# A change to a kernel

A Trainium2 kernel in Tile. Each change is traced through the code before it is run; then its result is given, and at the end why.

## The inputs

From the reference program:

~~~python
D_MODEL = 1024
BATCH = 1
SEQ = 512
DEPTH = 2
CHUNK = 64
SB_HEADS = 4
SB_HEAD_DIM = 64
SB_BLOCK = 128
GDN_HEADS = 4
GDN_HEAD_DIM = 128
GDN_CONV = 4
SC_WIDTH = 256
SC_CONV = 3
D_FF = 2816
PLE_DIM = 256
LN_EPS = 1e-5
NORM_EPS = 1e-6
ALPHA = (2 * DEPTH) ** 0.25
BETA = (8 * DEPTH) ** -0.25
SB_WIDTH = SB_HEADS * SB_HEAD_DIM
GDN_WIDTH = GDN_HEADS * GDN_HEAD_DIM
MIX_WIDTH = SB_WIDTH + GDN_WIDTH + SC_WIDTH
OFF_SB = 3 * SB_WIDTH
OFF_GDN_QKV = OFF_SB + 3 * GDN_WIDTH
OFF_GDN_Z = OFF_GDN_QKV + GDN_WIDTH
OFF_GDN_A = OFF_GDN_Z + GDN_HEADS
OFF_GDN_B = OFF_GDN_A + GDN_HEADS
IN_COLS = OFF_GDN_B + 3 * SC_WIDTH
kernel_name = 'hybrid_streaming_encoder_block'
_drawn_inputs = setup_inputs
def setup_inputs(seed: int = 0) -> dict:
    key = jax.random.key(seed)
    ks = jax.random.split(key, 16)
    def nrm(k, shape, scale):
        return scale * jax.random.normal(k, shape, jnp.float32)
    dt = jnp.exp(jax.random.uniform(ks[9], (DEPTH, GDN_HEADS), jnp.float32,
                                    math.log(1e-3), math.log(1e-1)))
    return {
        'x': nrm(ks[0], (BATCH, SEQ, D_MODEL), 1.0),
        'p': nrm(ks[1], (DEPTH, BATCH, SEQ, PLE_DIM), 1.0),
        'ln_g': 1.0 + nrm(ks[2], (DEPTH, 4, D_MODEL), 0.02),
        'ln_b': nrm(ks[3], (DEPTH, 4, D_MODEL), 0.02),
        'ffn_w_in': nrm(ks[4], (DEPTH, 2, D_MODEL, 2 * D_FF), D_MODEL ** -0.5),
        'ffn_w_out': nrm(ks[5], (DEPTH, 2, D_FF, D_MODEL), BETA * D_FF ** -0.5),
        'mix_w_in': nrm(ks[6], (DEPTH, D_MODEL, IN_COLS), D_MODEL ** -0.5),
        'gdn_conv_w': nrm(ks[7], (DEPTH, GDN_CONV, 3 * GDN_WIDTH), GDN_CONV ** -0.5),
        'gdn_a_log': jnp.log(jax.random.uniform(ks[8], (DEPTH, GDN_HEADS), jnp.float32, 1.0, 16.0)),
        'gdn_dt_bias': jnp.log(jnp.expm1(dt)),
        'gdn_norm_w': 1.0 + nrm(ks[10], (DEPTH, GDN_HEAD_DIM), 0.02),
        'sc_conv_w': nrm(ks[11], (DEPTH, SC_CONV, SC_WIDTH), SC_CONV ** -0.5),
        'mix_w_out': nrm(ks[12], (DEPTH, MIX_WIDTH, D_MODEL), BETA * MIX_WIDTH ** -0.5),
        'ple_w_proj': nrm(ks[13], (DEPTH, PLE_DIM, D_MODEL), BETA * PLE_DIM ** -0.5),
        'ple_w_gate': nrm(ks[14], (DEPTH, D_MODEL, D_MODEL), D_MODEL ** -0.5),
        'ple_b_gate': nrm(ks[15], (DEPTH, D_MODEL), 0.02),
    }
def setup_inputs(seed=0):
    import zlib
    import numpy as np
    out = dict(_drawn_inputs(seed))
    spreads = {}
    factors = {'gdn_norm_w': 8.0, 'ple_b_gate': 8.0}
    for name, (base, spread) in spreads.items():
        noise = np.random.default_rng([zlib.crc32(name.encode()), seed]).standard_normal(out[name].shape)
        drawn = base * np.exp(spread * noise) if base else spread * noise
        out[name] = __import__('jax').numpy.asarray(drawn.astype(out[name].dtype))
    for name, factor in factors.items():
        out[name] = (out[name] * factor).astype(out[name].dtype)
    return out
~~~

## The kernel

This version passes the check below.

~~~python
import math
from contextlib import ExitStack
import concourse.bass as bass
import concourse.tile as tile
from concourse import mybir
from concourse.masks import make_identity
from concourse._compat import with_exitstack
F16 = mybir.dt.float16
F32 = mybir.dt.float32
BF16 = mybir.dt.bfloat16
AF = mybir.ActivationFunctionType
ALU = mybir.AluOpType
PSUM = bass.MemoryType.PSUM
NOSYNC = mybir.DependencyInfo(mybir.DependencyClass.NoSync, mybir.DependencyReason.SCHED_ONLY)
P = 128
D = 1024
KD = D // P
S = 512
NT = S // P
DFF = 2816
MF = DFF // P
DEPTH = 2
ALPHA = (2 * DEPTH) ** 0.25
LN_EPS = 1e-5
NORM_EPS = 1e-6
WS = 256.0
IWS = 1.0 / WS
class Block:
    def __init__(self, ctx, tc, ins, out):
        self.tc, self.nc, self.ins, self.out = tc, tc.nc, ins, out
        nc = self.nc
        pool = lambda name, **k: ctx.enter_context(tc.tile_pool(name=name, **k))
        self.const = pool("const", bufs=1)
        self.act = pool("act", bufs=1)
        self.rawp = pool("rawp", bufs=2)
        self.w1 = pool("w1", bufs=5)
        self.w2 = pool("w2", bufs=4)
        self.tmp = pool("tmp", bufs=6)
        self.small = pool("small", bufs=4)
        self.dram = pool("dram", bufs=2, space=bass.MemoryType.DRAM)
        self.psa = pool("psa", bufs=3, space=PSUM)
        self.psb = pool("psb", bufs=5, space=PSUM)
        self.pending = []
        self.constants()
    def bank(self, name, shape=(P, 512)):
        return self.psb.tile(list(shape), F32, name=name, tag="psb")
    def acc(self, name):
        return self.psa.tile([P, 512], F32, name=name, tag="psa")
    def t2(self, name, shape=(P, 512), dt=F32):
        return self.tmp.tile(list(shape), dt, name=name, tag="t2")
    def constants(self):
        nc, const = self.nc, self.const
        self.ident = const.tile([P, P], F32, name="ident")
        make_identity(nc, self.ident)
        self.mhalf = const.tile([P, 16], F32, name="mhalf")
        nc.gpsimd.memset(self.mhalf, -0.5)
        self.ones = const.tile([P, P], F32, name="ones")
        nc.gpsimd.memset(self.ones, 1.0)
        def select(t, pattern, op, base, mult, fill=0.0):
            nc.gpsimd.affine_select(
                t, t, pattern=pattern, compare_op=op, fill=fill, base=base, channel_multiplier=mult
            )
        self.uin = const.tile([P, 2, 64], F32, name="uin")
        nc.gpsimd.memset(self.uin, 1.0)
        select(self.uin, [[64, 2], [1, 64]], ALU.is_ge, 0, -1)
        select(self.uin, [[-64, 2], [0, 64]], ALU.is_ge, 0, 1)
        self.lst = const.tile([P, 2, 64], F32, name="lst")
        nc.gpsimd.memset(self.lst, 1.0)
        select(self.lst, [[-64, 2], [-1, 64]], ALU.is_gt, 0, 1)
        select(self.lst, [[64, 2], [0, 64]], ALU.is_ge, 63, -1)
        self.usw = const.tile([P, 2, 64], F32, name="usw")
        nc.vector.tensor_copy(self.usw[:, 0], self.uin[:, 1])
        nc.vector.tensor_copy(self.usw[:, 1], self.uin[:, 0])
        self.sel = const.tile([P, 2, P], F32, name="sel")
        nc.gpsimd.memset(self.sel, 0.0)
        for c in range(2):
            nc.gpsimd.memset(self.sel[64 * c : 64 * c + 64, c], 1.0)
        self.m1 = const.tile([P, 64], F32, name="m1")
        nc.vector.tensor_tensor(self.m1, self.uin[:, 0], self.uin[:, 1], op=ALU.add)
        self.m2 = const.tile([P, 64], F32, name="m2")
        nc.vector.tensor_tensor(self.m2, self.lst[:, 0], self.lst[:, 1], op=ALU.add)
        big = self.t2("masks", (P, 2, 4, 16))
        self.mask16 = const.tile([P, 64], F32, name="mask16")
        self.mask32 = const.tile([P, 64], F32, name="mask32")
        nc.gpsimd.memset(big, 1.0)
        select(big, [[-64, 2], [-16, 4], [0, 16]], ALU.is_ge, -16, 1)
        select(big, [[64, 2], [16, 4], [0, 16]], ALU.is_ge, 31, -1)
        nc.gpsimd.memset(big[:, :, 1::2], 0.0)
        nc.vector.tensor_tensor(
            self.mask16.rearrange("p (a b) -> p a b", b=16), big[:, 0], big[:, 1], op=ALU.add
        )
        big = self.t2("masks", (P, 2, 64))
        nc.gpsimd.memset(big, 1.0)
        select(big, [[-64, 2], [0, 64]], ALU.is_ge, -32, 1)
        select(big, [[64, 2], [0, 64]], ALU.is_ge, 63, -1)
        nc.gpsimd.memset(big[:, :, 32:], 0.0)
        nc.vector.tensor_tensor(self.mask32, big[:, 0], big[:, 1], op=ALU.add)
        self.id16 = const.tile([P, 16, 16], F32, name="id16")
        nc.gpsimd.memset(self.id16, 0.0)
        select(self.id16, [[1, 16], [-1, 16]], ALU.not_equal, 0, 0, fill=1.0)
        self.later = const.tile([P, P], BF16, name="later")
        nc.gpsimd.memset(self.later, 0.0)
        select(self.later, [[1, P]], ALU.is_gt, 0, -1, fill=-1e30)
        self.identb = const.tile([P, P], BF16, name="identb")
        nc.vector.tensor_copy(self.identb, self.ident)
        self.ntri = const.tile([P, P], F16, name="ntri")
        nc.gpsimd.memset(self.ntri, -1.0)
        select(self.ntri, [[-1, P]], ALU.is_ge, 0, 1)
        self.nones = const.tile([P, P], F16, name="nones")
        nc.gpsimd.memset(self.nones, -1.0)
    def split(self, w, raw):
        nc = self.nc
        for c in range(2):
            cs = slice(c * 1024, (c + 1) * 1024)
            nc.scalar.activation(w[:, 0, cs], raw[:, cs], AF.Copy, scale=WS)
            nc.vector.scalar_tensor_tensor(
                w[:, 1, cs], raw[:, cs], WS, w[:, 0, cs], op0=ALU.mult, op1=ALU.subtract
            )
    def load_cols(self, src, c0, pool=None):
        raw = self.rawp.tile([P, 2048], F32, name="raw", tag="raw")
        self.nc.sync.dma_start(
            raw.rearrange("p (k f) -> p k f", k=KD),
            src[:, c0 : c0 + 256].rearrange("(k p) f -> p k f", p=P),
        )
        w = (pool or self.w1).tile([P, 2, 2048], F16, name="w", tag="w")
        self.split(w, raw)
        return w.rearrange("p h (k f) -> p h k f", k=KD)
    def load_rows(self, src, k, pool=None):
        raw = self.rawp.tile([P, 2048], F32, name="raw", tag="raw")
        self.nc.sync.dma_start(
            raw.rearrange("p (k f) -> p k f", k=2),
            src[k * P : (k + 2) * P, :].rearrange("(k p) f -> p k f", p=P),
        )
        w = (pool or self.w2).tile([P, 2, 2048], F16, name="w", tag="w")
        self.split(w, raw)
        return w.rearrange("p h (k f) -> p h k f", k=2)
    def ln_consts(self, i, j, pool, tag=None, **k):
        g = pool.tile([P, D], F32, name="ln_gb", tag=tag or "ln_gb", **k)
        b = pool.tile([P, D], F32, name="ln_bb", tag=tag or "ln_bb", **k)
        self.nc.sync.dma_start(g, self.ins["ln_g"][i, j : j + 1, :].to_broadcast([P, D]))
        self.nc.sync.dma_start(b, self.ins["ln_b"][i, j : j + 1, :].to_broadcast([P, D]))
        return g, b
    def layer_norm(self, t, y, gb, last=False):
        nc = self.nc
        g, b = gb
        st = self.small.tile([P, 2, 6], F32, name="st")
        for h in range(2):
            nc.vector.bn_stats(st[:, h], y[:, h * 512 : (h + 1) * 512])
        mv = self.small.tile([P, 2], F32, name="mv")
        nc.vector.bn_aggr(mv, st.rearrange("p a b -> p (a b)"))
        rs = self.small.tile([P, 2], F32, name="rs")
        nc.vector.tensor_scalar(rs[:, 0:1], mv[:, 1:2], LN_EPS / ALPHA**2, None, op0=ALU.add)
        nc.gpsimd.tensor_tensor(rs[:, 1:2], rs[:, 0:1], self.mhalf[:, 0:1], op=ALU.pow)
        nc.vector.scalar_tensor_tensor(
            rs[:, 0:1], mv[:, 0:1], -1.0, rs[:, 1:2], op0=ALU.mult, op1=ALU.mult
        )
        for h in range(2):
            yh = y[:, h * 512 : (h + 1) * 512]
            nc.scalar.activation(yh, yh, AF.Identity, bias=rs[:, 0:1], scale=rs[:, 1:2])
            nc.vector.tensor_tensor(yh, yh, g[:, h * 512 : (h + 1) * 512], op=ALU.mult)
            nc.vector.tensor_tensor(yh, yh, b[:, h * 512 : (h + 1) * 512], op=ALU.add)
            if last:
                nc.sync.dma_start(
                    self.out[t * P : (t + 1) * P, h * 512 : (h + 1) * 512], yh
                )
            else:
                self.pending.append((self.xT, t, y, h))
    def flush(self):
        for p in self.pending:
            self.to_T(*p)
        self.pending = []
    def to_T(self, xT, t, y, h):
        nc = self.nc
        ps = self.bank("ps_t", (P, 4, P))
        for k in range(4):
            c = h * 512 + k * P
            nc.tensor.transpose(ps[:, k], y[:, c : c + P], self.ident)
        hi = xT[:, 0, 4 * h : 4 * h + 4, t * P : (t + 1) * P]
        lo = xT[:, 1, 4 * h : 4 * h + 4, t * P : (t + 1) * P]
        nc.scalar.activation(hi, ps, AF.Copy)
        nc.vector.tensor_tensor(lo, ps, hi, op=ALU.subtract)
    def mm3(self, ps, a, b, first, last):
        nc = self.nc
        nc.tensor.matmul(ps, a[0], b[0], start=first, stop=False)
        nc.tensor.matmul(ps, a[0], b[1], start=False, stop=False)
        nc.tensor.matmul(ps, a[1], b[0], start=False, stop=last)
    def ffn(self, i, f, j, last=False):
        nc = self.nc
        w_in, w_out = self.ins["ffn_w_in"][i, f], self.ins["ffn_w_out"][i, f]
        xT, x = self.xT, self.x
        self.xT = self.act.tile([P, 2, KD, S], F16, name="xT", tag="xT", bufs=2)
        groups = [(0, 8), (8, 16), (16, MF)]
        with self.tc.tile_pool(name="ffn", bufs=2, reuse_waits="tile") as pool:
            for gi, (m0, m1) in enumerate(groups):
                if gi == 1:
                    gb = self.ln_consts(i, j, pool, bufs=1)
                hT = pool.tile([P, 2, 8, S], F16, name="hT")
                for mp in range(m0, m1, 2):
                    ring = self.w2 if mp < 4 else self.w1
                    wg = self.load_cols(w_in, mp * P, ring)
                    wu = self.load_cols(w_in, DFF + mp * P, ring)
                    def project(ps, w, m, a, b):
                        for k in range(KD):
                            self.mm3(
                                ps[:, a:b],
                                [w[:, h, k, (m - mp) * P : (m - mp + 1) * P] for h in range(2)],
                                [xT[:, h, k, a:b] for h in range(2)], k == 0, k == KD - 1,
                            )
                    ahead = []
                    if mp == 0:
                        ahead = [(self.acc(n), w, m) for n, w, m in
                                 (("pg", wg, 0), ("pu", wu, 0), ("pg", wg, 1))]
                        for args in ahead:
                            project(*args, 0, 384)
                        self.flush()
                        for args in ahead:
                            project(*args, 384, 512)
                    for m in (mp, mp + 1):
                        ps = []
                        for name, w in (("pg", wg), ("pu", wu)):
                            if ahead:
                                ps.append(ahead.pop(0)[0])
                            else:
                                ps.append(self.acc(name))
                                project(ps[-1], w, m, 0, 512)
                        sg = self.t2("sg")
                        self.ffn_end = nc.scalar.activation(sg, ps[0], AF.Silu, scale=IWS)
                        nc.vector.scalar_tensor_tensor(
                            sg, ps[1], IWS, sg, op0=ALU.mult, op1=ALU.mult
                        )
                        hi, lo = hT[:, 0, m - m0], hT[:, 1, m - m0]
                        nc.scalar.activation(hi, sg, AF.Copy)
                        nc.vector.tensor_tensor(lo, sg, hi, op=ALU.subtract)
                wo = [self.load_rows(w_out, k) for k in range(m0, m1, 2)]
                for t in range(NT):
                    self.out_proj(t, hT, wo, m1 - m0, 0.5 * IWS / ALPHA)
                    self.flush()
                    if gi == len(groups) - 1:
                        self.layer_norm(t, x[:, t], gb, last)
    def out_proj(self, t, aT, wo, n, scale):
        for h in range(2):
            po = self.acc("po")
            for m in range(n):
                self.mm3(
                    po,
                    [aT[:, q, m, t * P : (t + 1) * P] for q in range(2)],
                    [wo[m // 2][:, q, m % 2, h * 512 : (h + 1) * 512] for q in range(2)],
                    m == 0,
                    m == n - 1,
                )
            xs = self.x[:, t, h * 512 : (h + 1) * 512]
            self.nc.vector.scalar_tensor_tensor(xs, po, scale, xs, op0=ALU.mult, op1=ALU.add)
    def ple(self, i, j, last=False):
        nc, ins, x, xT = self.nc, self.ins, self.x, self.xT
        self.xT = self.act.tile([P, 2, KD, S], F16, name="xT", tag="xT", bufs=2)
        with self.tc.tile_pool(name="ple", bufs=1, reuse_waits="tile") as pool:
            pr = [self.t2("pr", (P, 2, 256)) for _ in range(2)]
            for h in range(2):
                nc.sync.dma_start(
                    pr[h], ins["p"][i, 0, 256 * h : 256 * h + 256].rearrange("(t p) e -> p t e", p=P)
                )
            wg = [self.load_rows(ins["ple_w_gate"][i], k, self.w1) for k in range(0, KD, 2)]
            wp = self.load_rows(ins["ple_w_proj"][i], 0, self.w1)
            bg = pool.tile([P, D], F32, name="bg")
            nc.sync.dma_start(bg, ins["ple_b_gate"][i : i + 1, :].to_broadcast([P, D]))
            gb = self.ln_consts(i, j, pool)
            pT = pool.tile([P, 2, 2, S], F16, name="pT")
            for t in range(NT):
                ts = slice(t * P, (t + 1) * P)
                pgs = [self.acc("pgate") for _ in range(2)]
                for h in range(2):
                    hs = slice(h * 512, (h + 1) * 512)
                    for m in range(KD):
                        self.mm3(
                            pgs[h], [xT[:, q, m, ts] for q in range(2)],
                            [wg[m // 2][:, q, m % 2, hs] for q in range(2)], m == 0, m == KD - 1,
                        )
                if t == 0:
                    for c in range(2):
                        ps = self.bank("ps_p", (P, NT, P))
                        for tt in range(NT):
                            nc.tensor.transpose(
                                ps[:, tt], pr[tt // 2][:, tt % 2, c * P : (c + 1) * P], self.ident
                            )
                        hi = pT[:, 0, c].rearrange("p (t q) -> p t q", t=NT)
                        nc.scalar.activation(hi, ps, AF.Copy)
                        nc.vector.tensor_tensor(
                            pT[:, 1, c].rearrange("p (t q) -> p t q", t=NT), ps, hi,
                            op=ALU.subtract,
                        )
                self.flush()
                for h in range(2):
                    hs = slice(h * 512, (h + 1) * 512)
                    gt = self.t2("gate")
                    nc.vector.scalar_tensor_tensor(
                        gt, pgs[h], IWS, bg[:, hs], op0=ALU.mult, op1=ALU.add
                    )
                    nc.scalar.activation(gt, gt, AF.Sigmoid)
                    pp = self.acc("pp")
                    for m in range(2):
                        self.mm3(
                            pp, [pT[:, q, m, ts] for q in range(2)],
                            [wp[:, q, m, hs] for q in range(2)], m == 0, m == 1,
                        )
                    nc.vector.scalar_tensor_tensor(
                        gt, pp, IWS / ALPHA, gt, op0=ALU.mult, op1=ALU.mult
                    )
                    nc.vector.tensor_tensor(x[:, t, hs], x[:, t, hs], gt, op=ALU.add)
                self.layer_norm(t, x[:, t], gb, last)
    def mix(self, i, j, last=False):
        with self.tc.tile_pool(name="mix", bufs=1, reuse_waits="tile") as pool:
            self.mix_body(i, j, last, pool)
    def after(self, later, earlier):
        self.tc.add_manual_dep(later.ins, earlier.ins.name, NOSYNC, reason="activation tables")
    def silu(self, out, a, scale=1.0):
        self.after(self.nc.scalar.activation(out, a, AF.Silu, scale=scale), self.sb_end)
    def proj_T(self, w, xT, c, name):
        ps = self.acc(name)
        for k in range(KD):
            self.mm3(
                ps, [w[:, h, k, c * P : (c + 1) * P] for h in range(2)],
                [xT[:, h, k] for h in range(2)], k == 0, k == KD - 1,
            )
        return ps
    def mix_body(self, i, j, last, pool):
        nc, ins, xT, x = self.nc, self.ins, self.xT, self.x
        sm = self.small
        w_in = ins["mix_w_in"][i]
        H, C, G16 = 4, 64, NT * 4
        OFF_Q, OFF_K, OFF_V, OFF_Z, OFF_AB, OFF_SC = 768, 1280, 1792, 2304, 2816, 2824
        rows = sm.tile([55, P], F32, name="rows", bufs=1)
        nc.sync.dma_start(rows[0:48], ins["gdn_conv_w"][i].rearrange("t (c p) -> (t c) p", p=P))
        nc.sync.dma_start(rows[48:54], ins["sc_conv_w"][i].rearrange("t (c p) -> (t c) p", p=P))
        nc.sync.dma_start(rows[54:55], ins["gdn_norm_w"][i : i + 1, :])
        hd = sm.tile([P, 2, H], F32, name="hd", bufs=1)
        nc.sync.dma_start(hd[:, 0], ins["gdn_a_log"][i : i + 1, :].to_broadcast([P, H]))
        nc.sync.dma_start(hd[:, 1], ins["gdn_dt_bias"][i : i + 1, :].to_broadcast([P, H]))
        rab = sm.tile([P, KD, 8], F32, name="rab", bufs=1)
        nc.sync.dma_start(rab, w_in[:, OFF_AB : OFF_AB + 8].rearrange("(k p) f -> p k f", p=P))
        wab = sm.tile([P, 2, KD, 8], F16, name="wab", bufs=1)
        nc.scalar.activation(wab[:, 0], rab, AF.Copy, scale=WS)
        nc.vector.scalar_tensor_tensor(
            wab[:, 1], rab, WS, wab[:, 0], op0=ALU.mult, op1=ALU.subtract
        )
        wsv = self.load_cols(w_in, 512)
        ps = self.bank("ps_rows", (P, 64))
        nc.tensor.transpose(ps[:, :55], rows, self.ident[:55, :55])
        cw = pool.tile([P, 64], F32, name="cw")
        nc.vector.tensor_scalar(cw[:, 0:48], ps[:, 0:48], IWS, None, op0=ALU.mult)
        nc.vector.tensor_copy(cw[:, 48:55], ps[:, 48:55])
        nega = pool.tile([P, H], F32, name="nega")
        tables = nc.scalar.preload_act_table_set("natural_log_exp_and_others")
        self.after(tables, self.ffn_end)
        self.after(nc.scalar.activation(nega, hd[:, 0], AF.Exp), tables)
        nc.vector.tensor_scalar(nega, nega, -1.0, None, op0=ALU.mult)
        sbv = pool.tile([P, NT, 256], F32, name="sbv")
        ab = pool.tile([P, NT, 8], F32, name="ab")
        for t in range(NT):
            if t == 3:
                self.flush()
            ts = slice(t * P, (t + 1) * P)
            pab = self.bank("pab", (P, 8))
            for k in range(KD):
                self.mm3(pab, [xT[:, h, k, ts] for h in range(2)],
                         [wab[:, h, k] for h in range(2)], k == 0, k == KD - 1)
            nc.vector.tensor_scalar(ab[:, t], pab, IWS, None, op0=ALU.mult)
            pv = self.acc("pv")
            for k in range(KD):
                self.mm3(pv[:, :256], [xT[:, h, k, ts] for h in range(2)],
                         [wsv[:, h, k] for h in range(2)], k == 0, k == KD - 1)
            nc.scalar.activation(sbv[:, t], pv[:, :256], AF.Copy, scale=IWS)
        g = pool.tile([P, NT, H], F32, name="g")
        beta = pool.tile([P, NT, H], F32, name="beta")
        sp = sm.tile([P, NT, H], F32, name="spa")
        nc.vector.tensor_tensor(
            g, ab[:, :, 0:4], hd[:, 1:2].to_broadcast([P, NT, H]), op=ALU.add
        )
        nc.scalar.activation(sp, g, AF.Abs)
        nc.scalar.activation(sp, sp, AF.Exp, scale=-1.0)
        nc.scalar.activation(sp, sp, AF.Ln, bias=1.0)
        nc.vector.scalar_tensor_tensor(g, g, 0.0, sp, op0=ALU.max, op1=ALU.add)
        nc.vector.tensor_tensor(
            g, g, nega.rearrange("p (a h) -> p a h", a=1).to_broadcast([P, NT, H]), op=ALU.mult
        )
        nc.scalar.activation(beta, ab[:, :, 4:8], AF.Exp, scale=-1.0)
        nc.vector.tensor_scalar(beta, beta, 1.0, None, op0=ALU.add)
        nc.vector.reciprocal(beta, beta)
        g16 = g.rearrange("p t h -> p (t h)")
        b16 = beta.rearrange("p t h -> p (t h)")
        pe = self.bank("pe", (P, 5, G16))
        nc.tensor.matmul(pe[:, 0], self.uin, g16, start=True, stop=True)
        nc.tensor.matmul(pe[:, 1], self.usw, g16, start=True, stop=True)
        nc.tensor.matmul(pe[:, 2], self.lst, g16, start=True, stop=True)
        for c in range(2):
            nc.tensor.matmul(pe[:, 3 + c], self.sel[:, c], g16, start=True, stop=True)
        eg = pool.tile([P, 5, G16], F32, name="eg")
        nc.scalar.activation(eg, pe, AF.Exp)
        E = pool.tile([P, G16, C], F32, name="E")
        ET = pool.tile([P, G16, C], F32, name="ET")
        for dst, tri, m in ((E, self.uin, self.m2), (ET, self.lst, self.m1)):
            gm = [self.t2("gm", (P, 8, C)) for _ in range(2)]
            for a in range(2):
                a8 = slice(8 * a, 8 * a + 8)
                nc.vector.tensor_tensor(
                    gm[a], g16[:, a8].rearrange("p (a b) -> p a b", b=1).to_broadcast([P, 8, C]),
                    m.rearrange("p (a b) -> p a b", a=1).to_broadcast([P, 8, C]), op=ALU.mult,
                )
                pl = self.bank("pl", (P, 8, C))
                nc.tensor.matmul(pl, tri, gm[a], start=True, stop=True)
                nc.scalar.activation(dst[:, a8], pl, AF.Exp)
                nc.vector.tensor_tensor(
                    dst[:, a8], dst[:, a8],
                    m.rearrange("p (a b) -> p a b", a=1).to_broadcast([P, 8, C]), op=ALU.mult,
                )
        sbq = pool.tile([P, 2, S], F32, name="sbq", tag="m4", bufs=2)
        sbk = pool.tile([P, 2, S], F32, name="sbk", tag="m4", bufs=2)
        for dst, c0, sc in ((sbq, 0, 0.125 * IWS), (sbk, 256, IWS)):
            w = self.load_cols(w_in, c0)
            for e in range(2):
                nc.scalar.activation(dst[:, e], self.proj_T(w, xT, e, "psb"), AF.Copy, scale=sc)
        mT = self.act.tile([P, 2, KD, S], F16, name="mT", tag="xT", bufs=2)
        hlb = pool.tile([P, 4, 2, 512], F16, name="hl", tag="tu")
        pav, hls = [None] * 2, [[None] * NT for _ in range(H)]
        for n_u, (h, kts) in enumerate(((0, (2, 3)), (0, (1,)), (1, (2, 3)), (0, (0,)), (1, (1,)), (2, (2, 3)),
                       (1, (0,)), (2, (1,)), (3, (2, 3)), (2, (0,)), (3, (1,)), (3, (0,)))):
            hp, e = divmod(h, 2)
            es = slice(64 * e, 64 * e + 64)
            off = {k: 256 * (k == 3) for k in kts}
            n = 512 if kts == (0,) else 384
            zb = self.bank("zb")[:, :n]
            zt = {k: zb[:, off[k] : off[k] + S - k * P] for k in kts}
            for k in kts:
                nc.tensor.matmul(
                    zt[k], sbk[es, hp, k * P : (k + 1) * P], sbq[es, hp, k * P :],
                    start=k == kts[0], stop=False, skip_group_check=True,
                )
                nc.tensor.matmul(
                    zt[k][:, :P], self.identb, self.later, start=False, stop=False,
                    skip_group_check=True,
                )
            l = self.t2("sp")[:, :n]
            nc.vector.tensor_scalar(l, zb, 40.0, None, op0=ALU.min)
            nc.scalar.activation(l, l, AF.Exp)
            nc.scalar.activation(l, l, AF.Ln, bias=1.0)
            nc.vector.tensor_tensor(l, zb, l, op=ALU.max)
            pair = hlb[:, n_u % 4]
            nc.scalar.activation(pair[:, 0, :n], l, AF.Copy)
            nc.vector.tensor_tensor(pair[:, 1, :n], l, pair[:, 0, :n], op=ALU.subtract)
            for k in kts:
                hls[h][k] = pair[:, :, off[k] : off[k] + S - k * P]
            for k in reversed(kts):
                for k2 in range(NT - 1, k - 1, -1):
                    lhs = self.ntri if k2 == k else self.nones
                    for q in range(2):
                        nc.tensor.matmul(
                            zt[k][:, (k2 - k) * P :], lhs, hls[h][k2][:, q], start=False,
                            stop=k2 == k and q == 1, skip_group_check=True,
                        )
            at = self.t2("att")[:, :n]
            self.sb_end = nc.scalar.activation(at, zb, AF.Exp)
            if e == 0 and kts[0] == 2:
                pav[hp] = self.bank("pav")
            for k in kts:
                a0 = at[:, off[k] : off[k] + S - k * P]
                nc.tensor.matmul(
                    pav[hp][es, k * P :], sbv[:, k, 64 * h : 64 * h + 64], a0,
                    start=k == 2, stop=k == 0, skip_group_check=True,
                )
            if e == 1 and kts == (0,):
                nc.scalar.activation(mT[:, 0, hp], pav[hp], AF.Copy)
                nc.vector.tensor_tensor(mT[:, 1, hp], pav[hp], mT[:, 0, hp], op=ALU.subtract)
        kq2 = [
            self.w2.tile([P, 2, NT, 4, C], F32, name="kq", tag="w") for _ in range(2)
        ]
        kq = [kq2[h // 2][:, h % 2] for h in range(H)]
        bv = self.w2.tile([P, NT, H, P], F32, name="bv", tag="w")
        kdec = self.w2.tile([P, NT, H, P], F32, name="kdec", tag="w")
        ssk = pool.tile([P, NT, H], F32, name="ssk")
        rk = pool.tile([P, 4, NT, H], F32, name="rk")
        def conv(ps, c):
            a = pool.tile([P, S], F32, name="conv", tag="cv", bufs=8)
            w = lambda tap: cw[:, tap * 12 + c : tap * 12 + c + 1]
            nc.scalar.activation(a, ps, AF.Copy, scale=w(3))
            for tap in (2, 1, 0):
                d = 3 - tap
                nc.vector.scalar_tensor_tensor(
                    a[:, d:], ps[:, : S - d], w(tap), a[:, d:], op0=ALU.mult, op1=ALU.add
                )
            return a
        def bc(cols, n=P):
            m = cols.shape[-1]
            return cols.rearrange("p (m a) -> p m a", a=1).to_broadcast([P, m, n])
        for hp in range(2):
            w = self.load_cols(w_in, OFF_K + 256 * hp)
            for e in range(2):
                h = 2 * hp + e
                a = conv(self.proj_T(w, xT, e, "pk"), 4 + h)
                self.silu(a, a)
                nc.vector.tensor_copy(
                    kq[h][:, :, 0::3, :], a.rearrange("p (t s c) -> p t s c", t=NT, s=2)
                )
                pt = self.bank("pkt", (P, NT, P))
                for t in range(NT):
                    nc.tensor.transpose(pt[:, t], a[:, t * P : (t + 1) * P], self.ident)
                sq = self.t2("sq", (P, NT, P))
                nc.scalar.activation(sq, pt, AF.Square)
                nc.vector.tensor_reduce(
                    ssk[:, :, h], sq, axis=mybir.AxisListType.X, op=ALU.add
                )
                nc.vector.tensor_tensor(
                    kdec[:, :, h], pt, bc(eg[:, 2].rearrange("p (t h) -> p t h", h=H)[:, :, h]),
                    op=ALU.mult,
                )
        nc.vector.tensor_scalar(ssk, ssk, NORM_EPS, None, op0=ALU.add)
        nc.gpsimd.tensor_tensor(
            rk[:, 0], ssk, self.mhalf.rearrange("p (t h) -> p t h", h=H), op=ALU.pow
        )
        nc.vector.tensor_tensor(rk[:, 1], rk[:, 0], beta, op=ALU.mult)
        nc.vector.scalar_tensor_tensor(
            rk[:, 2], rk[:, 0], -1.0, rk[:, 1], op0=ALU.mult, op1=ALU.mult
        )
        nc.vector.tensor_tensor(
            rk[:, 3], rk[:, 2], eg[:, 0].rearrange("p (t h) -> p t h", h=H), op=ALU.mult
        )
        cneg = rk[:, 3].rearrange("p t h -> p (t h)")
        nb2 = rk[:, 2].rearrange("p t h -> p (t h)")
        M = E
        for a in range(2):
            a8 = slice(8 * a, 8 * a + 8)
            pm = self.bank("pm", (P, 2, H, C))
            for t in range(2):
                for h in range(H):
                    for c in range(2):
                        ks = kq[h][:, 2 * a + t, 3 * c]
                        nc.tensor.matmul(
                            pm[64 * c : 64 * c + 64, t, h], ks, ks, start=True, stop=True
                        )
            nc.vector.tensor_tensor(M[:, a8], M[:, a8], bc(nb2[:, a8], C), op=ALU.mult)
            nc.vector.tensor_tensor(
                M[:, a8], M[:, a8], pm.rearrange("p t h c -> p (t h) c"), op=ALU.mult
            )
        dm = self.dram.tile([8, 16, 16, 16], F32, name="dm")
        for b in range(8):
            nc.sync.dma_start(
                dm[b].rearrange("g r j -> r g j"),
                M[16 * b : 16 * b + 16, :, 16 * (b % 4) : 16 * (b % 4) + 16],
            )
        mb = self.t2("mb", (P, 16, 16))
        nc.sync.dma_start(mb, dm.rearrange("b g r j -> (b g) r j"))
        X = pool.tile([P, 2, 16, 16], F32, name="X")
        pr = self.t2("prod", (P, 16, 16))
        nc.vector.tensor_copy(X[:, 0], self.id16)
        for r in range(1, 16):
            nc.vector.tensor_tensor(
                pr[:, :r, :r], mb[:, r : r + 1, :r].to_broadcast([P, r, r]),
                X[:, 0, :r, :r].rearrange("p j c -> p c j"), op=ALU.mult,
            )
            nc.vector.tensor_reduce(
                X[:, 0, r, :r], pr[:, :r, :r], axis=mybir.AxisListType.X, op=ALU.add
            )
        nc.vector.tensor_copy(X[:, 1], X[:, 0].rearrange("p i j -> p j i"))
        dx = self.dram.tile([8, 2, 16, 16, 16], F32, name="dx")
        for u in range(2):
            nc.sync.dma_start(dx[:, u].rearrange("b g r j -> b g (r j)"), X[:, u])
        TU = pool.tile([P, 2, G16, C], F32, name="TU", tag="tu")
        nc.gpsimd.memset(TU, 0.0)
        for b in range(8):
            nc.sync.dma_start(
                TU[16 * b : 16 * b + 16, :, :, 16 * (b % 4) : 16 * (b % 4) + 16].rearrange(
                    "r u g j -> r (u g) j"
                ),
                dx[b].rearrange("u g r j -> r (u g) j"),
            )
        T, U = ([TU[:, u, 8 * a : 8 * a + 8] for a in range(2)] for u in range(2))
        Ms = pool.tile([P, G16, C], F32, name="Ms", tag="m4", bufs=2)
        nc.gpsimd.tensor_tensor(
            Ms, M, self.mask16.rearrange("p (a b) -> p a b", a=1).to_broadcast([P, G16, C]),
            op=ALU.mult,
        )
        nc.gpsimd.tensor_tensor(
            M, M, self.mask32.rearrange("p (a b) -> p a b", a=1).to_broadcast([P, G16, C]),
            op=ALU.mult,
        )
        def blocks(lhs, rhs, name):
            ps = self.bank(name, (P, 8, C))
            for n in range(8):
                for c in range(2):
                    cs = slice(64 * c, 64 * c + 64)
                    nc.tensor.matmul(
                        ps[cs, n], lhs[cs, n], rhs[cs, n], start=True, stop=True
                    )
            return ps
        Q = pool.tile([P, G16, C], F32, name="Q", tag="m4", bufs=2)
        for step, Mx in enumerate((Ms, M)):
            for a in range(2):
                a8 = slice(8 * a, 8 * a + 8)
                nc.scalar.activation(Q[:, a8], blocks(Mx[:, a8], U[a], "pq"), AF.Copy)
                pu = blocks(T[a], Q[:, a8], "pu")
                if step == 0:
                    pt = blocks(Q[:, a8], T[a], "ptt")
                nc.vector.tensor_tensor(U[a], U[a], pu, op=ALU.add)
                if step == 0:
                    nc.vector.tensor_tensor(T[a], T[a], pt, op=ALU.add)
        for hp in range(2):
            w = self.load_cols(w_in, OFF_V + 256 * hp)
            for e in range(2):
                h = 2 * hp + e
                a = conv(self.proj_T(w, xT, e, "pvv"), 8 + h)
                self.silu(a, a)
                pt = self.bank("pvt", (P, NT, P))
                for t in range(NT):
                    nc.tensor.transpose(pt[:, t], a[:, t * P : (t + 1) * P], self.ident)
                nc.vector.tensor_tensor(bv[:, :, h], pt, bc(rk[:, 1, :, h]), op=ALU.mult)
        pss = self.bank("pss", (P, H, NT))
        for hp in range(2):
            w = self.load_cols(w_in, OFF_Q + 256 * hp)
            for e in range(2):
                h = 2 * hp + e
                a = conv(self.proj_T(w, xT, e, "pqq"), h)
                self.silu(kq[h][:, :, 1:3, :], a.rearrange("p (t s c) -> p t s c", t=NT, s=2))
                sq = self.t2("sqq", (P, NT, 2, C))
                for s in range(2):
                    nc.scalar.activation(sq[:, :, s], kq[h][:, :, 2 - s], AF.Square)
                for t in range(NT):
                    nc.tensor.matmul(
                        pss[:, h, t : t + 1], sq[:, t], self.ones[:, 0:1], start=True, stop=True
                    )
        rq = pool.tile([P, 2, H, NT], F32, name="rq")
        nc.vector.tensor_scalar(rq[:, 1], pss, NORM_EPS, None, op0=ALU.add)
        nc.gpsimd.tensor_tensor(
            rq[:, 0], rq[:, 1], self.mhalf.rearrange("p (t h) -> p t h", h=H), op=ALU.pow
        )
        nc.vector.tensor_tensor(rq[:, 1], rq[:, 0], rq[:, 0], op=ALU.mult)
        QK = ET
        for a in range(2):
            a8 = slice(8 * a, 8 * a + 8)
            pm = self.bank("pqk", (P, 2, H, C))
            for t in range(2):
                for h in range(H):
                    for c in range(2):
                        nc.tensor.matmul(
                            pm[64 * c : 64 * c + 64, t, h], kq[h][:, 2 * a + t, 3 * c],
                            kq[h][:, 2 * a + t, 1 + c], start=True, stop=True,
                        )
            nc.vector.tensor_tensor(
                QK[:, a8], QK[:, a8], pm.rearrange("p t h c -> p (t h) c"), op=ALU.mult
            )
        zT = self.w1.tile([P, H, S], F32, name="zT", tag="w")
        for hp in range(2):
            w = self.load_cols(w_in, OFF_Z + 256 * hp)
            for e in range(2):
                self.silu(zT[:, 2 * hp + e], self.proj_T(w, xT, e, "pz"), scale=IWS)
        St = None
        for t in range(NT):
            o = pool.tile(list((P, H, P)), F32, name="o", tag="cv", bufs=8)
            scan_first = self.tc.high_priority(offset=2000)
            scan_first.__enter__()
            for c in range(2):
                hs, os_ = slice(64 * c, 64 * c + 64), slice(64 - 64 * c, 128 - 64 * c)
                first, final = t == 0 and c == 0, t == NT - 1 and c == 1
                if not first:
                    pks = self.bank("pks", (P, H, P))
                    r2 = pool.tile(list((P, H, P)), F32, name="r2", tag="cv", bufs=8)
                    for h in range(H):
                        nc.tensor.matmul(
                            pks[:, h], kq[h][:, t, 2 * c : 2 * c + 2], St[:, h], start=True, stop=True
                        )
                        nc.vector.scalar_tensor_tensor(
                            r2[hs, h], pks[hs, h], cneg[hs, 4 * t + h : 4 * t + h + 1],
                            bv[hs, t, h], op0=ALU.mult, op1=ALU.add,
                        )
                        nc.scalar.activation(
                            o[os_, h], pks[os_, h], AF.Copy,
                            scale=eg[os_, 1, 4 * t + h : 4 * t + h + 1],
                        )
                else:
                    r2 = bv[:, t]
                pvn = self.bank("pvn", (P, H, P))
                vn = pool.tile(list((P, H, P)), F32, name="vn", tag="cv", bufs=8)
                for h in range(H):
                    nc.tensor.matmul(
                        pvn[hs, h], U[t // 2][hs, 4 * (t % 2) + h], r2[hs, h], start=True, stop=True
                    )
                    nc.scalar.activation(vn[hs, h], pvn[hs, h], AF.Copy)
                if not final:
                    pst = self.bank("pst", (P, H, P))
                    Sn = pool.tile([P, H, P], F32, name="St", tag="St", bufs=2)
                    for h in range(H):
                        nc.tensor.matmul(
                            pst[:, h], kdec[hs, t, h], vn[hs, h], start=True, stop=True
                        )
                        if first:
                            nc.vector.tensor_copy(Sn[:, h], pst[:, h])
                        else:
                            nc.vector.scalar_tensor_tensor(
                                Sn[:, h], St[:, h], eg[:, 3 + c, 4 * t + h : 4 * t + h + 1],
                                pst[:, h], op0=ALU.mult, op1=ALU.add,
                            )
                    St = Sn
                po = self.bank("po_g", (P, H, P))
                for h in range(H):
                    nc.tensor.matmul(
                        po[os_, h], QK[hs, 4 * t + h], vn[hs, h], start=True, stop=True
                    )
                if first:
                    nc.vector.tensor_copy(o[os_], po[os_])
                else:
                    nc.vector.tensor_tensor(o[os_], o[os_], po[os_], op=ALU.add)
            scan_first.__exit__(None, None, None)
            norm_next = self.tc.high_priority(offset=400)
            norm_next.__enter__()
            sq = pool.tile(list((P, H, P)), F32, name="sqo", tag="cv", bufs=8)
            nc.scalar.activation(sq, o, AF.Square)
            ss = sm.tile([P, 2, H], F32, name="sso")
            nc.vector.tensor_reduce(ss[:, 0], sq, axis=mybir.AxisListType.X, op=ALU.add)
            nc.vector.tensor_tensor(ss[:, 0], ss[:, 0], rq[:, 1, :, t], op=ALU.mult)
            nc.vector.tensor_scalar(
                ss[:, 0], ss[:, 0], 1.0 / (P * P), NORM_EPS, op0=ALU.mult, op1=ALU.add
            )
            nc.gpsimd.tensor_tensor(ss[:, 1], ss[:, 0], self.mhalf[:, :H], op=ALU.pow)
            nc.vector.scalar_tensor_tensor(
                ss[:, 1], ss[:, 1], P**-0.5, rq[:, 0, :, t], op0=ALU.mult, op1=ALU.mult
            )
            nc.vector.tensor_tensor(o, o, bc(ss[:, 1]), op=ALU.mult)
            pt = self.bank("pot", (P, H, 2, C))
            for h in range(H):
                nc.tensor.transpose(pt[:, h], o[:, h], self.ident)
            om = pool.tile(list((P, H, 2, C)), F32, name="om", tag="cv", bufs=8)
            for c in range(2):
                nc.vector.scalar_tensor_tensor(
                    om[:, :, c], pt[:, :, 1 - c], cw[:, 54:55],
                    zT[:, :, t * P + 64 * c : t * P + 64 * c + 64], op0=ALU.mult, op1=ALU.mult,
                )
            hi, lo = (mT[:, q, 2:6, t * P : (t + 1) * P] for q in range(2))
            omf = om.rearrange("p h c k -> p h (c k)")
            nc.scalar.activation(hi, omf, AF.Copy)
            nc.vector.tensor_tensor(lo, omf, hi, op=ALU.subtract)
            norm_next.__exit__(None, None, None)
        wh, wc, wb = (self.load_cols(w_in, OFF_SC + c) for c in (512, 256, 0))
        for c in range(2):
            hb = self.t2("hb")
            nc.scalar.activation(hb, self.proj_T(wh, xT, c, "psh"), AF.Copy, scale=IWS)
            nc.vector.scalar_tensor_tensor(
                hb, self.proj_T(wc, xT, c, "psc"), IWS, hb, op0=ALU.mult, op1=ALU.mult
            )
            a = self.t2("sca")
            w = lambda tap: cw[:, 48 + 2 * tap + c : 49 + 2 * tap + c]
            nc.vector.tensor_scalar(a, hb, w(2), None, op0=ALU.mult)
            for tap in (1, 0):
                d = 2 - tap
                nc.vector.scalar_tensor_tensor(
                    a[:, d:], hb[:, : S - d], w(tap), a[:, d:], op0=ALU.mult, op1=ALU.add
                )
            nc.vector.scalar_tensor_tensor(
                a, self.proj_T(wb, xT, c, "psbb"), IWS, a, op0=ALU.mult, op1=ALU.mult
            )
            nc.scalar.activation(mT[:, 0, 6 + c], a, AF.Copy)
            nc.vector.tensor_tensor(mT[:, 1, 6 + c], a, mT[:, 0, 6 + c], op=ALU.subtract)
        gb = self.ln_consts(i, j, pool, tag="m4", bufs=2)
        wo = [self.load_rows(ins["mix_w_out"][i], k, self.w1) for k in range(0, KD, 2)]
        self.xT = self.act.tile([P, 2, KD, S], F16, name="xT", tag="xT", bufs=2)
        for t in range(NT):
            self.out_proj(t, mT, wo, KD, IWS / ALPHA)
            self.flush()
            self.layer_norm(t, x[:, t], gb, last)
    def load_x(self):
        self.xT = self.act.tile([P, 2, KD, S], F16, name="xT", tag="xT", bufs=2)
        self.x = self.act.tile([P, NT, D], F32, name="x_tok")
        for t in range(NT):
            self.nc.sync.dma_start(self.x[:, t], self.ins["x"][0, t * P : (t + 1) * P, :])
            for h in range(2):
                self.to_T(self.xT, t, self.x[:, t], h)
@with_exitstack
def encoder_block(ctx: ExitStack, tc: tile.TileContext, ins, out, stages="fmfp", layers=range(DEPTH)):
    k = Block(ctx, tc, ins, out)
    k.load_x()
    n = [(i, s) for i in layers for s in enumerate(stages)]
    for i, (j, s) in n:
        last = (i, (j, s)) == n[-1]
        if s == "f":
            k.ffn(i, 0 if j == 0 else 1, j, last)
        elif s == "m":
            k.mix(i, j, last)
        elif s == "p":
            k.ple(i, j, last)
_INS = ["x", "p", "ln_g", "ln_b", "ffn_w_in", "ffn_w_out", "mix_w_in", "gdn_conv_w", "gdn_a_log",
        "gdn_dt_bias", "gdn_norm_w", "sc_conv_w", "mix_w_out", "ple_w_proj", "ple_w_gate", "ple_b_gate"]
def kernel(**inputs):
    import numpy as np
    import concourse.bacc as bacc
    from concourse.bass_utils import run_bass_kernel_spmd
    nc = bacc.Bacc("TRN2", target_bir_lowering=False, num_devices=1)
    arrays, aps = {}, {}
    for name in _INS:
        a = np.ascontiguousarray(inputs[name])
        arrays[f"in_{name}"] = a
        aps[name] = nc.dram_tensor(f"in_{name}", a.shape, mybir.dt.from_np(a.dtype), kind="ExternalInput").ap()
    out = nc.dram_tensor("out_0", (S, D), F32, kind="ExternalOutput").ap()
    with tile.TileContext(nc) as tc:
        encoder_block(tc, aps, out)
    r = run_bass_kernel_spmd(nc, [arrays], core_ids=[0])
    return r.results[0]["out_0"].reshape(1, S, D)
~~~

## The check

Each version is built for the chip and then run in the instruction-level simulator with its race detector on. The run must end, and the outputs must be finite and agree with the reference within bounds. A version can fail by a data race, a semaphore race, a deadlock, NaN or inf, wrong values, a read of memory that it has not written, or a refusal by the build. The simulator fills memory that was never written with NaN and refuses most reads of bytes that still belong to an earlier tile. Tile gives a tile its slot at its first write; tiles of one tag take their slots in the order in which the code first writes them, while other ready work may be reordered; a deadlock over slots is found when the kernel is built. The race detector takes semaphore waits and drains, with what follows from them, as order. Queue order serves between TensorE's matmuls and transposes, except in the row-tile case below; on another engine it does not order a compute instruction's write after an earlier compute instruction's read, whatever the distance. It also counts as data races, when nothing orders them, two engines on one PSUM bank and 32-partition quadrant, reads included; two matmuls from different row tiles of one tiling mode into one bank and quadrant; and two Pool instructions in which different Q7 cores both read or both write the same 16 partitions, the cores being counted from each operand's start partition. A wait on an engine's compute instruction covers its earlier compute instructions. Most reads of SBUF or PSUM bytes last written under another tensor's name are refused, padding included.

## Change 1, to the kernel above

~~~diff
--- before.py
+++ after.py
@@ -109,13 +109,12 @@
         self.nones = const.tile([P, P], F16, name="nones")
         nc.gpsimd.memset(self.nones, -1.0)
     def split(self, w, raw):
-        nc = self.nc
         for c in range(2):
             cs = slice(c * 1024, (c + 1) * 1024)
-            nc.scalar.activation(w[:, 0, cs], raw[:, cs], AF.Copy, scale=WS)
-            nc.vector.scalar_tensor_tensor(
-                w[:, 1, cs], raw[:, cs], WS, w[:, 0, cs], op0=ALU.mult, op1=ALU.subtract
-            )
+            self.split_part(w[:, 0, cs], w[:, 1, cs], raw[:, cs])
+    def split_part(self, hi, lo, raw):
+        self.nc.scalar.activation(hi, raw, AF.Copy, scale=WS)
+        self.nc.vector.scalar_tensor_tensor(lo, raw, WS, hi, op0=ALU.mult, op1=ALU.subtract)
     def load_cols(self, src, c0, pool=None):
         raw = self.rawp.tile([P, 2048], F32, name="raw", tag="raw")
         self.nc.sync.dma_start(
@@ -197,8 +196,11 @@
                 hT = pool.tile([P, 2, 8, S], F16, name="hT")
                 for mp in range(m0, m1, 2):
                     ring = self.w2 if mp < 4 else self.w1
-                    wg = self.load_cols(w_in, mp * P, ring)
-                    wu = self.load_cols(w_in, DFF + mp * P, ring)
+                    if self.start:
+                        wg, wu = self.load_start(w_in, xT)
+                    else:
+                        wg = self.load_cols(w_in, mp * P, ring)
+                        wu = self.load_cols(w_in, DFF + mp * P, ring)
                     def project(ps, w, m, a, b):
                         for k in range(KD):
                             self.mm3(
@@ -766,10 +768,29 @@
     def load_x(self):
         self.xT = self.act.tile([P, 2, KD, S], F16, name="xT", tag="xT", bufs=2)
         self.x = self.act.tile([P, NT, D], F32, name="x_tok")
-        for t in range(NT):
-            self.nc.sync.dma_start(self.x[:, t], self.ins["x"][0, t * P : (t + 1) * P, :])
-            for h in range(2):
-                self.to_T(self.xT, t, self.x[:, t], h)
+        self.start = True
+        for t in range(NT - 1):
+            self.load_tile(self.xT, t)
+        self.flush()
+    def load_tile(self, xT, t):
+        self.nc.sync.dma_start(self.x[:, t], self.ins["x"][0, t * P : (t + 1) * P, :])
+        self.pending += [(xT, t, self.x[:, t], h) for h in range(2)]
+    def load_start(self, w_in, xT):
+        self.start = False
+        raws = [self.rawp.tile([P, KD, 256], F32, name="raw", tag="raw") for _ in range(2)]
+        ws = [self.w2.tile([P, 2, KD, 256], F16, name="w", tag="w") for _ in range(2)]
+        for c in range(2):
+            cs = slice(c * P, (c + 1) * P)
+            for raw, w, c0 in zip(raws, ws, (0, DFF)):
+                self.nc.sync.dma_start(
+                    raw[:, :, cs],
+                    w_in[:, c0 + c * P : c0 + (c + 1) * P].rearrange("(k p) f -> p k f", p=P),
+                )
+                for k in (slice(0, 4), slice(4, 8)):
+                    self.split_part(w[:, 0, k, cs], w[:, 1, k, cs], raw[:, k, cs])
+            if c == 0:
+                self.load_tile(xT, NT - 1)
+        return ws
 @with_exitstack
 def encoder_block(ctx: ExitStack, tc: tile.TileContext, ins, out, stages="fmfp", layers=range(DEPTH)):
     k = Block(ctx, tc, ins, out)
~~~

### Trace

1. The hunks, in order.
 - `split`: its two instructions move into `split_part(hi, lo, raw)`; same `cs` halves, no new buffers.
 - `ffn`: when `self.start` is true, `wg, wu = self.load_start(w_in, xT)` replaces two `load_cols`; tags "raw" and "w" of `w2`.
 - `load_x`: sets `self.start`, loads token tiles 0 to 2, then calls `flush`; touches `x_tok`, `xT` and the "psb" banks.
 - `load_tile` (new): one DMA into `x[:, t]` and two `pending` entries.
 - `load_start` (new): two raw tiles, two w tiles, four weight DMAs, eight `split_part` calls, and `load_tile` of tile 3 between the column halves.

2. `split` through `split_part`. For c=0, `w[:, 0, 0:1024]` receives Copy(raw·256), then `w[:, 1, 0:1024]` receives raw·256 − hi. The arguments reach `hi`, `lo` and `raw` in the right positions. `self.nc` replaces the removed local `nc`, which nothing else in `split` used. The instructions are the same as before.

3. Which `xT` does tile 3 go to? `ffn` runs `xT, x = self.xT, self.x` before `self.xT = self.act.tile(...)`. The local `xT` is therefore the tile that `load_x` made, and it is the one handed to `load_start(w_in, xT)`. `load_tile(xT, NT - 1)` stores it in the pending tuple rather than reading `self.xT` at flush time. Had it used `self.xT`, the transposes would have landed in the next stage's tile; it does not.

4. Who writes `xT` before each read? `load_x` runs t = 0, 1, 2, giving pending entries (0,0),(0,1),(1,0),(1,1),(2,0),(2,1). `flush` runs `to_T` for each and empties the list. Each call writes hi and lo for four k values and 128 token columns, so columns 0:384 are complete for all 8 k. In `ffn` with gi=0, mp=0, `ahead` is non-empty, and `project(*args, 0, 384)` reads only `xT[:, h, k, 0:384]`. Columns 384:512 are unwritten then and are not read. Next, `self.flush()` finds exactly (xT,3,x[:,3],0) and (xT,3,x[:,3],1) and writes columns 384:512. `project(*args, 384, 512)` is written after it. The fourth projection, `pu` with m=1, reads 0:512 and is written after the flush as well. In program order each read follows its write, so Tile records the dependencies.

5. Could the pending list hold something stale, or be flushed too early? `load_x` empties it and nothing appends until `load_start`. Between that call and the flush stand only three `acc` tiles and their projections. `flush` iterates over `self.pending` while `to_T` does not append. The list is clean afterwards, and the `self.flush()` in the `out_proj` loop finds it empty until `layer_norm` appends.

6. `x_tok`. Tile 3 is written by the DMA in `load_tile` before the transposes of `y[:, c : c + P]` in `to_T`, and before `out_proj` adds onto `xs`. All four tiles are thus loaded before use. The slice `"x"[0, 384:512, :]` is in range for S=512.

7. Weight coverage. Take w_in columns: for c=0, raw 0 gets columns 0:128 and raw 1 gets 2816:2944; for c=1, 128:256 and 2944:3072. The old loads were columns 0:256 and 2816:3072, so the same data arrives. Destination `raw[:, :, cs]` is [128, 8, 128] and the source after the rearrange is [128, 8, 128]. The runs are 512 bytes. The splits use k 0:4 and 4:8 with `cs`, which covers all eight k for each half. Each split reads columns that the DMA just above wrote, and no raw or w byte stays unwritten.

8. Does the layout match `project`? It indexes `w[:, h, k, (m - mp) * P : ...]`. `load_cols` returned a "p h k f" view with k of 8 and f of 256; `load_start` returns a tile shaped [P, 2, KD, 256], the same strides and the same index order. With mp=0, m=0 uses columns 0:128 (c=0) and m=1 uses 128:256 (c=1). `zip(..., (0, DFF))` puts the gate first and the up projection second, as `wg, wu` expects.

9. Slots. A raw tile is 8·256·4 = 8192 bytes, as 2048 F32 was; a w tile is 2·8·256·2 = 8192 bytes, as before. The ring at mp=0 was `self.w2` because mp < 4, and `load_start` also uses `self.w2`, so the ring balance does not move. First writes come as raw 0, w 0, raw 1, w 1, which fits two raw slots and four w2 slots. Can the interleaving deadlock? The c=1 splits need only slots already held; mp=2's raw tiles wait for the c=1 splits of the first pair, which wait on DMAs alone. No cycle forms. The tile 3 DMA writes `x_tok`, already allocated.

10. PSUM. `ahead` holds all three "psa" slots while `flush` takes "psb" banks, of which there are five, so `to_T` does not wait on the accumulators. The second `project` on 384:512 opens with `start=k == 0`, which clears the written bits of the whole bank; the Trainium skill's PSUM page says this clears bits and not data. The 0:384 group has then finished, so its sums stand. ScalarE and VectorE reads of one "ps_t" bank are chained by `lo` reading `hi`.

11. Operand legality. `hi` and `lo` are fp16 SBUF views [128, 4, 128] starting at partition 0, and `raw` is an fp32 view of the same shape. Both VectorE SBUF inputs begin in quadrant 0, so the quadrant rule of the Trainium skill's VectorE page is kept. DMAs go out on `nc.sync` with equal dtypes, which suits HWDGE.

12. Is `self.start` always defined and used once? `encoder_block` calls `k.load_x()` before any stage, and the first stage is "f". `load_start` clears the flag at once; the later three `ffn` calls go down the `else` branch. No method is called `start`, so nothing is shadowed.

13. Weighing. The riskiest new access is the read of token columns 384:512 of the first `xT`, now produced late. It is closed by `self.flush()` standing before `project(*args, 384, 512)`, together with the old `xT` kept in the tuple. Values, slots and the order in which the raw and w tiles are first written all match the former loads, so the forecast is that the version passes.

Verdict before the run: it passes the check (chance of passing: 95 in 100).

### Result

The version passed the check.

## Why change 1 passed

A near version read memory that it had not written, or went out of bounds:

~~~text
RuntimeError: Attempt to read data for sbuf tensor xT_143 (id: 24) accessed memory that's uninitialized
~~~

From that version to this one:

~~~diff
--- before.py
+++ after.py
@@ -198,5 +198,5 @@
                     ring = self.w2 if mp < 4 else self.w1
                     if self.start:
-                        wg, wu = self.load_start(w_in)
+                        wg, wu = self.load_start(w_in, xT)
                     else:
                         wg = self.load_cols(w_in, mp * P, ring)
@@ -771,10 +771,10 @@
         self.start = True
         for t in range(NT - 1):
-            self.load_tile(t)
+            self.load_tile(self.xT, t)
         self.flush()
-    def load_tile(self, t):
+    def load_tile(self, xT, t):
         self.nc.sync.dma_start(self.x[:, t], self.ins["x"][0, t * P : (t + 1) * P, :])
-        self.pending += [(self.xT, t, self.x[:, t], h) for h in range(2)]
-    def load_start(self, w_in):
+        self.pending += [(xT, t, self.x[:, t], h) for h in range(2)]
+    def load_start(self, w_in, xT):
         self.start = False
         raws = [self.rawp.tile([P, KD, 256], F32, name="raw", tag="raw") for _ in range(2)]
@@ -790,5 +790,5 @@
                     self.split_part(w[:, 0, k, cs], w[:, 1, k, cs], raw[:, k, cs])
             if c == 0:
-                self.load_tile(NT - 1)
+                self.load_tile(xT, NT - 1)
         return ws
 @with_exitstack
~~~

The easiest place to break is token tile 3 of the first `xT`. `ffn` takes `xT, x = self.xT, self.x` and then rebinds `self.xT` to a new tile of the same tag, before the mp loop calls `load_start`. Tile 3 is now loaded inside that call, after the rebind.

What keeps it right is `self.load_tile(xT, NT - 1)` with `self.pending += [(xT, t, self.x[:, t], h) for h in range(2)]`. The old tile travels in the tuple, so `self.flush()` writes its columns 384:512 before `project(*args, 384, 512)` reads them. `project(*args, 0, 384)` needs only tiles 0 to 2, which `load_x` flushed.

The near version queued `(self.xT, t, self.x[:, t], h)`. In `load_x` that still named the right tile; in `load_start` it named the new one. Tile 3's transposes therefore went to the new tile, and columns 384:512 of the old one stayed unwritten. The message, "sbuf tensor xT_143" with "uninitialized" memory, fits this. It prints neither the columns nor the reader, which is likely the first matmul of the 384:512 projection.

The deciding rule, that most reads need an earlier write under that tile's name, comes from the check and the message; the rebinding comes from the code. On a chip the near version would likely multiply stale bytes (not run).

The trace in hindsight. The forecast was right. Step 3 decided it: it named the rebinding of `self.xT` and said that using it would send the transposes to "the next stage's tile", which is what the near version did. Step 4 closed the order, with 0:384 ready from `load_x` and 384:512 written by the second flush.

One phrase is false. Step 9 says the c=1 splits "wait on DMAs alone"; the VectorE half of `split_part` also reads `hi`, which ScalarE has just written. No cycle follows, since that ScalarE copy needs only the DMA and a slot already held.

The pass settles the slot order of the interleaved raw and w tiles when the kernel is built, and the split accumulation groups in the simulator only. No step rested on lines left out.

To carry over. When a load or a queued write is moved past a line that rebinds an attribute such as `self.xT`, check which tile the attribute names at the moment the work is queued, and that every column read later is written in that same tile.
